# A change to a kernel

A Trainium2 kernel in raw Bass. Each change is traced through the code before it is run; then its result is given, and at the end why.

## The inputs

From the reference program:

~~~python
D_MODEL = 1024
BATCH = 1
SEQ = 512
DEPTH = 1
CONV_W = D_MODEL // 2
N_HEADS = 8
HEAD_DIM = (D_MODEL - CONV_W) // N_HEADS
ATTN_W = N_HEADS * HEAD_DIM
IN_COLS = 3 * CONV_W + 3 * ATTN_W
CONV_K = 3
D_FF = 2816
PLE_DIM = 256
DILATED_PAIRS = ((128, 1), (512, 4), (2048, 16))
BLOCK = 128
EPS = 1e-6
MIX_WIDTH = D_MODEL
A_HEADS = 4
A_DV = MIX_WIDTH // 2 // A_HEADS
A_DK = A_DV // 2
B_HEADS = 4
B_DV = MIX_WIDTH // 2 // B_HEADS
B_DK = B_DV // 2
A_QK = A_HEADS * A_DK
A_V = A_HEADS * A_DV
B_QK = B_HEADS * B_DK
B_V = B_HEADS * B_DV
GLA_RANK = 16
GLA_GATE_TEMP = 16.0
CONV_W_2 = 3
CHUNK = 64
IN_WIDTHS = (2 * A_QK, A_V, A_V, 4 * A_HEADS, B_QK, B_QK, B_V, B_V, 2 * GLA_RANK)
IN_COLS_2 = 2 * A_QK + A_V + A_V + 4 * A_HEADS + B_QK + B_QK + B_V + B_V + 2 * GLA_RANK
_drawn_inputs = setup_inputs
def setup_inputs(seed=0):
    out = dict(first_inputs(seed))
    for name, value in second_inputs(seed + 1).items():
        if name != "x":
            out[name + "_2"] = value
    return out
def setup_inputs(seed=0):
    import zlib
    import numpy as np
    out = dict(_drawn_inputs(seed))
    spreads = {}
    factors = {'conv_b': 7.12,
     'ffn_conv_b': 8.0,
     'g_ple': 6.096,
     'mlstm_conv_b_2': 4.954,
     'mlstm_norm_2': 3.201,
     'gla_b_2': 34.865,
     'ffn_conv_b_2': 6.084,
     'gla_norm_2': 5.644}
    for name, (base, spread) in spreads.items():
        noise = np.random.default_rng([zlib.crc32(name.encode()), seed]).standard_normal(out[name].shape)
        drawn = base * np.exp(spread * noise) if base else spread * noise
        out[name] = __import__('jax').numpy.asarray(drawn.astype(out[name].dtype))
    for name, factor in factors.items():
        out[name] = (out[name] * factor).astype(out[name].dtype)
    return out
~~~

## The kernel

This version passes the check below. Parts that the changes do not touch are left out, as marked.

~~~python
from contextlib import ExitStack
import concourse.bass as bass
from concourse import mybir
F32 = mybir.dt.float32
F32R = mybir.dt.float32r
ALU = mybir.AluOpType
ACT = mybir.ActivationFunctionType
P = 128
T = 512
NT = T // P
D = 1024
DK = D // P
DFF = 2816
FC = DFF // P
CW = 512
CK = CW // P
H1 = 8
HD = 64
H2 = 4
DV = 128
UW = 8 * P
NS = 4
# ... lines 23 to 37 left out
NPRM = _param_columns()
class Stage:
    def __init__(self, sem, base):
        self.sem = sem
        self.base = base
UNITS = {}
def _unit_table():
# ... lines 45 to 51 stand in the diff
    return at
NU = _unit_table()
DOWN_TILES = (6, 6, 5, 5)
def tokens(j, n=1):
    return slice(j * P, (j + n) * P)
def build(nc, dram, out, stop=None):
    ctx = ExitStack()
    with ctx:
        base = [(nc.sbuf_base + 63) // 64 * 64]
        def put(name, shape, dt, at=None):
            size = 4
            for s in shape[1:]:
                size *= s
            if at is None:
                at = base[0]
                base[0] += (size + 31) // 32 * 32
            return nc.alloc_sbuf_tensor_at(name, shape, dt, offset=at)
        KB = 1024
        X = put("X", [P, DK, T], F32)
# ... lines 71 to 73 left out
        A_at = base[0]
# ... lines 75 to 77 left out
        WH = put("WH", [P, NS, UW], F32R)
        WL = put("WL", [P, NS, UW], F32R)
        TMP_at = base[0]
        TMP = put("TMP", [P, 4, T], F32)
# ... lines 82 to 84 left out
        RS = put("RS", [P, T], F32)
        PRM = put("PRM", [P, NPRM], F32)
        CST = put("CST", [P, 3, P], F32)
        COL = put("COL", [P, 256], F32)
        assert base[0] <= nc.sbuf_usable_end, (base[0], nc.sbuf_usable_end)
        IDENT, INVD, BONE = (CST[:, i, :] for i in range(3))
        YH = put("YH", [P, DK, T], F32R, S_at)
        YL = put("YL", [P, DK, T], F32R, S_at + 16 * KB)
# ... lines 93 to 100 left out
        RC = COL[:, 252:256]
# ... lines 102 to 108 left out
        GH = put("GH", [P, DK, T], F32R, S_at)
        GL = put("GL", [P, DK, T], F32R, S_at + 16 * KB)
        R = S_at + 32 * KB
        VB = put("VB", [P, NT, CW], F32, R)
        YB = put("YB", [P, H2, T], F32, R + 8 * KB)
        AO = put("AO", [P, NT, CW], F32, R + 16 * KB)
        Q2 = put("Q2", [P, 2, T], F32, R + 24 * KB)
        K2 = put("K2", [P, 2, T], F32, R + 28 * KB)
        XG = put("XG", [P, 2, T], F32, R + 32 * KB)
        SA = put("SA", [P, 2, T], F32, R + 36 * KB)
        QB = put("QB", [P, 2, T], F32, R + 40 * KB)
        KB_ = put("KB", [P, 2, T], F32, R + 44 * KB)
        LM = put("LM", [P, 8 * P], F32, R + 48 * KB)
        AK = put("AK", [P, 2, T], F32, R + 52 * KB)
# ... lines 123 to 131 stand in the diff
        MIX = put("MIX", [P, DK, T], F32, S_at + 32 * KB)
        MIX2 = put("MIX2", [P, DK, T], F32, A_at)
        PS = ctx.enter_context(nc.psum_tensor("PS", [P, 8, T], F32))
        pb = [PS[:, i, :] for i in range(8)]
        def sem(name):
            return ctx.enter_context(nc.semaphore(name))
        def prm(name, i=0, rows=slice(0, P)):
            return PRM[rows, PCOLS[name] + i:PCOLS[name] + i + 1]
# ... lines 140 to 161 left out
        BSS, MSS, DN, NRM = COL[:, 128:144], COL[:, 144:160], COL[:, 164:172], COL[:, 172:204]
        CUM = (XG[:, 0, :], XG[:, 1, :], YB[:, 2, :], YB[:, 3, :])
        GATE = ((TMP[:, 2, :], TMP[:, 3, :]), (TMP[:, 0, :], TMP[:, 1, :]),
# ... lines 165 to 168 left out
        EPS_C, EPS64_C, ONE_C = prm("eps", 0), prm("eps", 1), prm("eps", 2)
        s_raw = [sem(f"s_raw{i}") for i in range(NS)]
        s_hi = sem("s_hi")
        s_split = sem("s_split")
        s_used = sem("s_used")
# ... lines 174 to 196 left out
        FS = {"ffn": {}, "ffn2": {}}
        for w in ("pad", "t1", "ta", "t3", "act", "up", "h", "sh", "sl"):
            s_chunk = sem(f"s_ffn_{w}")
            FS["ffn"][w], FS["ffn2"][w] = Stage(s_chunk, 0), Stage(s_chunk, FC)
        s_pin, s_ph, s_pl, s_pgt, s_sg, s_pm, s_ppj, s_pp = (
            sem(f"s_{w}") for w in ("pin", "ph", "pl", "pgt", "sg", "pm", "ppj", "pp"))
# ... lines 203 to 208 stand in the diff
        SBANK = (1, 6)
        PBANK = (2, 3, 7, 1)
        s_mix, s_mix2, s_bcc = sem("s_mix"), sem("s_mix2"), sem("s_bcc")
        (s_sel, s_row, s_rw8, s_gabs, s_stk, s_stt, s_cols, s_dup, s_kqf, s_gpr, s_lax, s_la, s_xg, s_lm) = (
            sem(f"s_{w}") for w in ("sel", "row", "rw8", "gabs", "stk", "stt", "cols", "dup", "kqf", "gpr", "lax",
                                      "la", "xg", "lm"))
        s_vb, s_aof, s_dd, s_ee, s_lv, s_gs, s_gb, s_sad, s_sao, s_go, s_oc, s_ybq = (
            sem(f"s_{w}") for w in ("vb", "aof", "dd", "ee", "lv", "gs", "gb", "sad", "sao", "go", "oc", "ybq"))
        s_apad, s_a1, s_a3, s_aqk, s_br, s_va, s_zero = (
            sem(f"s_{w}") for w in ("apad", "a1", "a3", "aqk", "br", "va", "zero"))
        s_bc, s_ms2, s_ad, s_w, s_sw, s_mo, s_hb, s_hf, s_hst, s_gn, s_y2, s_y2t, s_y2h, s_y2l = (
# ... lines 220 to 222 left out
        LIMIT = {"mixer1": UNITS["ffn"][0], "block1": UNITS["bva"][0]}.get(stop, NU)
# ... lines 224 to 237 left out
        def each_unit(eng, step, start=0, limit=LIMIT):
            for u0, iters, widths in runs(start, limit):
                n = len(widths)
                first = 1 if u0 == 0 or iters == 1 else 0
                if first:
                    for j in range(n):
                        step(u0, 0, n, j, widths[j])
                    if u0 == 0 and eng.engine == nc.sync.engine:
                        eng.dma_start(BT[:], dram["bias"]).then_inc(s_bt, 16)
                if iters > first:
                    with eng.Fori(first, iters) as i:
                        for j in range(n):
                            step(u0, i, n, j, widths[j])
        @block.sync
        def _(sp):
            for k in range(0, DK, 2):
                sp.dma_start(X[:, k:k + 2, :], dram["x"][:, k:k + 2, :]).then_inc(s_xin[k // 2], 16)
# ... lines 255 to 257 left out
            def load(u0, i, n, j, width):
                slot = (u0 + j) % NS
                wait(sp, s_split, i, n, u0 + j - NS + 1)
                if isinstance(i, int):
                    src = dram["w"][u0 + j + n * i, :, 0:width]
                else:
                    src = dram["w"][bass.ds(i * n + (u0 + j), 1), :, 0:width].rearrange("o p w -> p (o w)")
                sp.dma_start(RAW[:, slot, 0:width], src).then_inc(s_raw[slot], 16)
            each_unit(sp, load)
            last = {"mixer1": "ffn", "block1": "mix2"}.get(stop, "fpost")
            for k in range(DK):
                ge(sp, s_x[last], k + 1)
                sp.dma_start(out[:, k, :], X[:, k, :]).then_inc(s_out, 16)
            sp.wait_ge(s_out, 16 * DK)
        @block.gpsimd
        def _(pool):
            def split(u0, i, n, j, width):
                slot = (u0 + j) % NS
                wait(pool, s_used, i, n, u0 + j - NS + 1)
                wait(pool, s_raw[slot], i, 16 * n // NS, 16 * ((u0 + j) // NS + 1))
                nc.gpsimd.tensor_scalar(WH[:, slot, 0:width], RAW[:, slot, 0:width], 1.0, 1.0, ALU.mult, ALU.mult).then_inc(s_hi, 1)
                wait(pool, s_hi, i, n, u0 + j + 1)
                nc.gpsimd.tensor_tensor(WL[:, slot, 0:width], RAW[:, slot, 0:width],
                                        WH[:, slot, 0:width].bitcast(F32), ALU.subtract).then_inc(s_split, 1)
# ... lines 282 to 290 left out
            pool.wait_ge(s_used, UNITS["bva"][0])
# ... lines 292 to 294 left out
            def distance(h, l):
# ... lines 296 to 304 left out
                ref = x[:, :, b - 1:b].to_broadcast([P, T // (2 * b), 2 * b])
                nc.gpsimd.tensor_tensor(DIST[g % 3].rearrange("p (n w) -> p n w", w=2 * b), x, ref,
                                        ALU.subtract).then_inc(s_dd, 1)
            split_unit("ao", 0)
            split_unit("ao", 1)
            for l in range(NL):
                distance(0, l)
                if l == 2 or l == 5:
# ... lines 313 to 319 stand in the diff
                    split_unit(*u)
                for l in range(3, NL):
# ... lines 322 to 328 stand in the diff
                for m in tiles:
                    nc.gpsimd.tensor_tensor(mix[:, m, :], mix[:, m, :], RS[:], ALU.mult).then_inc(s_mn, 1)
            over_rms("post", MIX, s_mix, range(DK))
            each_unit(pool, split, UNITS["ffn2"][0] + NS, NU)
            over_rms("fpost", MIX2, s_mix2, range(OWN, DK))
        @block.tensor
        def _(pe):
            def mm3(o, lh, ll, rh, rl, start, stop):
                nc.tensor.matmul(o, lh, rh, start=start, stop=False)
                nc.tensor.matmul(o, lh, rl, start=False, stop=False)
                return nc.tensor.matmul(o, ll, rh, start=False, stop=stop)
            def ready(u):
                pe.wait_ge(s_split, u + 1)
            def col_tiles(u, slots, tiles, o, hi, lo, each=None, start=True, stop=True):
                s = u % NS
                for n, k in zip(slots, tiles):
                    if each is not None:
                        ge(pe, each, k + 1)
                    c = tokens(n)
                    ins = mm3(o, WH[:, s, c], WL[:, s, c], hi[:, k, :], lo[:, k, :],
                              start and n == slots[0], stop and n == slots[-1])
                return ins
            def col_unit(u, o, hi, lo, each=None):
                return col_tiles(u, range(DK), range(DK), o, hi, lo, each)
            def side_by_side(u0, banks, hi, lo, each, middle):
                for n in range(len(banks)):
                    ready(u0 + n)
                for k in range(DK):
                    ge(pe, each, k + 1)
                    for n, b in enumerate(banks):
# ... lines 359 to 361 left out
                        if k == DK - 1:
                            ins.then_inc(s_used, 1)
                            if n == 1:
                                middle()
            def row_unit(u, n, hi, lo, banks=4, each=None):
                s = u % NS
                if each is not None:
                    ge(pe, each, 2 * n + 2)
                for t in range(NT):
                    for kk in range(2):
                        k = 2 * n + kk
                        c = slice(kk * T, (kk + 1) * T)
                        ins = mm3(pb[banks + t], hi[:, k, tokens(t)], lo[:, k, tokens(t)], WH[:, s, c], WL[:, s, c],
                                  k == 0, k == DK - 1)
                return ins
# ... lines 377 to 385 left out
            u0 = UNITS["qk"][0]
# ... lines 387 to 470 left out
            def out_projection(name, each, free):
                for m in range(DK):
                    u = UNITS[name][0] + m
                    ready(u)
                    if m >= 2:
                        ge(pe, free, m - 1)
                    col_unit(u, pb[m % 2], YH, YL, each if m == 0 else None).then_inc(s_used, 1)
# ... lines 478 to 481 left out
            def ffn(f, norm, down, free):
                S, u0 = FS[f], UNITS[f][0]
# ... lines 484 to 497 left out
                u0 = UNITS[down][0]
# ... lines 499 to 572 left out
            for n in range(4):
                u = UNITS["ao"][0] + n
                ready(u)
                row_unit(u, n, GH, GL).then_inc(s_used, 1)
# ... lines 577 to 581 left out
            def level_step(h, j):
# ... lines 583 to 590 left out
                if n >= 2:
                    pe.wait_ge(s_sad, n - 1)
# ... lines 593 to 604 left out
            def mix_step(h, j):
                n = NT * h + j
                pe.wait_ge(s_sad, n + 1)
# ... lines 608 to 618 left out
            for h in range(H2):
                if h == 1:
                    pe.wait_ge(s_gr, H2)
                    key_query_units(1, 4)
                if h >= 2:
                    for m in range(2 * h - 4, 2 * h - 2):
                        u = UNITS["aqk"][0] + m
                        ready(u)
                        if m < 2:
                            pe.wait_ge(s_dup, 4)
                        else:
                            pe.wait_ge(s_apad, m - 1)
                        col_unit(u, pb[4 + m % 2], GH, GL).then_inc(s_used, 1)
                for j in range(NT + 1):
                    if j < NT:
# ... lines 634 to 649 stand in the diff
            def lstm_scores(n):
                h, j = divmod(n, NT)
                hp, ht = (h % 2) * HD, h // 2
                if j == 0:
                    if h == 0:
                        pe.wait_ge(s_zero, 32)
                        pe.wait_ge(s_sad, 4 * NT)
                        pe.wait_ge(s_sao, 4 * NT)
                    else:
                        pe.wait_ge(s_bcc, 2 * h)
# ... lines 660 to 664 left out
                if n == 0:
                    pe.wait_ge(s_aqk, 4)
                    pe.wait_ge(s_oc, H2)
                if n >= 2:
                    pe.wait_ge(s_sw, 2 * (n - 1))
                nc.tensor.matmul(pb[2 + n % 2], AK[hp:hp + HD, ht, tokens(j)], AQ[hp:hp + HD, ht, :],
                                 start=True, stop=True).then_inc(s_ms2, 1)
            def lstm_mix(n):
                h, j = divmod(n, NT)
# ... lines 674 to 680 stand in the diff
                    for i in tiles:
                        m = NT * d + i
                        first = j == (0 if d == 0 else i) and m % 3 == 0
# ... lines 684 to 704 stand in the diff
            statistic("fpost")
        @block.scalar
        def _(act):
            n_ac = [0]
            def link(ins):
                n_ac[0] += 1
                ins.then_inc(s_ac, 1)
                act.wait_ge(s_ac, n_ac[0])
            A = nc.scalar.activation
            def norm_tile(n, gain, i, per, j, hi, x=None, split=True):
                src = at(X, i, j, per) if x is None else x
                if split:
                    wait(act, s_x[n], i, per, j + 1)
                    A(at(hi, i, j, per), src, ACT.Copy, scale=prm_at(gain, 0, i, per, j)).then_inc(s_gh[n].sem, 1)
                wait(act, s_acc[n], i, per, j - 1)
                A(SQ[:, j % 2, :], src, ACT.Square).then_inc(s_sq[n].sem, 1)
            def norm_root(n, bank=6):
                ge(act, s_ms[n], 1)
                A(RS[:], pb[bank], ACT.Sqrt, bias=EPS_C).then_inc(s_sd[n].sem, 1)
            act.wait_ge(s_prm, 32)
            for k in range(DK):
                if k % 2 == 0:
                    act.wait_ge(s_xin[k // 2], 16)
                A(AH[:, k, :], X[:, k, :], ACT.Copy, scale=prm("g_mix", k)).then_inc(s_gh["mix"].sem, 1)
                if k >= 2:
                    ge(act, s_acc["mix"], k - 1)
                A(SQ[:, k % 2, :], X[:, k, :], ACT.Square).then_inc(s_sq["mix"].sem, 1)
            norm_root("mix")
            A(RC, pb[7][:, 0:NT], ACT.Sqrt, bias=EPS_C).then_inc(s_rcd, 1)
            def head_root(u):
                act.wait_ge(s_hms, u + 1)
                q = u < CK
                A(SC[:, u % 2, :], pb[2 + u % 2], ACT.Sqrt, bias=EPS64_C if q else EPS_C,
                  scale=1.0 if q else 1.0 / HD).then_inc(s_hsd, 1)
            for u in range(8):
# ... lines 740 to 742 left out
                A(TMP[:, 2 + u % 2, :], TMP[:, u % 2, :], ACT.Square).then_inc(s_zsq, 1)
# ... lines 744 to 750 left out
            act.wait_ge(s_used, UNITS["v"][0] + 4)
            for t in range(NT):
                A(V[:, t, :], pb[4 + t], ACT.Copy, scale=RC[:, t:t + 1]).then_inc(s_v, 1)
# ... lines 754 to 809 left out
            def ffn(f, norm, func, down):
                S = FS[f]
                norm_root(norm)
                def chunk(i, j):
                    wait(act, S["pad"], i, 2, j + 1)
                    wait(act, S["h"], i, 2, j - 1)
                    A(TMP[:, j, :], PAD[:, j, 0:T], ACT.Identity, bias=prm_at("fcb" + sfx, 0, i, 2, j),
                      scale=prm_at("fcw" + sfx, 0, i, 2, j)).then_inc(S["t1"].sem, 1)
# ... lines 818 to 827 left out
                u0 = UNITS[down][0]
# ... lines 829 to 893 left out
            def gate_exp(h):
                gate, log = GATE[h]
# ... lines 896 to 899 left out
                A(log, log, ACT.Exp, scale=-1.0).then_inc(s_gx, 1)
            def gate_log(h):
                act.wait_ge(s_gx, h + 1)
                A(GATE[h][1], GATE[h][1], ACT.Ln, bias=ONE_C).then_inc(s_lax, 1)
            gate_exp(0)
            gate_exp(1)
            A(ROW[2], ROW[2], ACT.Ln, bias=ONE_C[rows]).then_inc(s_rw8, 1)
# ... lines 907 to 909 left out
            act.wait_ge(s_used, UNITS["bvb"][0] + 2)
            for t in range(NT):
                A(VB[:, t, :], pb[4 + t], ACT.Copy, scale=RC[:, t:t + 1]).then_inc(s_vb, 1)
# ... lines 913 to 917 left out
            def decay_step(h, l):
# ... lines 919 to 922 left out
                A(d[:, :, 1, :], d[:, :, 1, :], ACT.Exp, scale=1.0 / 16.0).then_inc(s_ee, 1)
            def conv_pair(m):
                dst = (AQ if m < 2 else AK)[:, m % 2, :]
                act.wait_ge(s_apad, m + 1)
                A(dst, PAD[:, 0, 0:T], ACT.Identity, bias=prm("mcb", m), scale=prm("mcw", m)).then_inc(s_a1, 1)
                act.wait_ge(s_a3, m + 1)
                A(dst, dst, ACT.Silu).then_inc(s_aqk, 1)
            def head_out(h):
                act.wait_ge(s_go, NT * (h + 1))
                act.wait_ge(s_lv, NL * min(h + 1, H2))
                A(YB[:, h, :], pb[3], ACT.Copy).then_inc(s_oc, 1)
            for h in range(H2):
# ... lines 935 to 938 left out
                if h == 0:
                    gate_columns()
                    act.wait_ge(s_used, UNITS["ao"][0] + 4)
                    for t in range(NT):
                        A(AO[:, t, :], pb[4 + t], ACT.Sigmoid, scale=RC[:, t:t + 1]).then_inc(s_aof, 1)
# ... lines 944 to 946 left out
                for j in range(NT):
# ... lines 948 to 957 left out
                    if j == 3 and h < H2 - 1:
                        for l in range(3):
                            decay_step(h + 1, l)
                    act.wait_ge(s_gb, n + 1)
                    if n >= 2:
                        act.wait_ge(s_go, n - 1)
                    parts = [c for c in (slice(0, j * P), slice((j + 1) * P, T)) if c.stop > c.start]
                    for c in parts:
# ... lines 966 to 985 stand in the diff
                    if j == 0:
                        act.wait_ge(s_bc, h + 1)
                        act.wait_ge(s_ybq, 1)
                        if h:
                            act.wait_ge(s_ad, 2 * n)
                            act.wait_ge(s_w, 2 * n)
                        for d in range(2):
                            A(TMP[:, 2 + d, :], pb[d], ACT.Copy).then_inc(s_bcc, 1)
                        act.wait_ge(s_bcc, 2 * h + 2)
                    for d in range(2):
                        c = CG[:, j, d, h + H2 * d:h + H2 * d + 1]
                        act.wait_ge(s_ad, 2 * n + d + 1)
                        off = slice((j + 1) * P, T) if d == 0 else slice(0, j * P)
                        if off.stop > off.start:
                            A(WT[:, n % 2, d, off], TMP[:, 2 + d, off], ACT.Exp, bias=c)
# ... lines 1001 to 1023 stand in the diff
            norm_root("fpost")
        @block.vector
        def _(dve):
            V_ = nc.vector
            n_vc = [0]
            def link(ins):
                n_vc[0] += 1
                ins.then_inc(s_vc, 1)
                dve.wait_ge(s_vc, n_vc[0])
# ... lines 1033 to 1037 left out
            def add_square(n, i, per, j):
# ... lines 1039 to 1041 left out
                else:
                    wait(dve, s_acc[n], i, per, j)
                    V_.tensor_tensor(ACC[:], ACC[:], SQ[:, j % 2, :], ALU.add).then_inc(s_acc[n].sem, 1)
            def norm_reciprocal(n, columns=0):
                ge(dve, s_sd[n], 1)
                V_.reciprocal(RS[:], RS[:]).then_inc(s_rs[n].sem, 1)
                ge(dve, s_rs[n], 1)
                if columns:
                    dve.wait_ge(s_rcd, columns)
                    V_.reciprocal(RC, RC).then_inc(s_rc, 1)
# ... lines 1052 to 1058 left out
            def normed(u):
# ... lines 1060 to 1062 left out
                V_.scalar_tensor_tensor((QT if u < CK else KT)[:, u % CK, :], TMP[:, u % 2, :],
                                        prm("qg" if u < CK else "kg"), r, ALU.mult, ALU.mult).then_inc(s_qk, 1)
            for u in range(8):
                dve.wait_ge(s_used, gq + u + 1)
# ... lines 1067 to 1070 left out
                V_.tensor_tensor(TMP[:, u % 2, :], pb[u % 2], RS[:], ALU.mult).then_inc(s_z, 1)
# ... lines 1072 to 1074 left out
            def conv_c(j):
                dve.wait_ge(s_used, uc + 3 * j + 1)
                V_.tensor_tensor(TMP[:, 0, :], pb[(3 * j) % 2], RS[:], ALU.mult).then_inc(s_cuf, 1)
            def conv_x(j):
                dve.wait_ge(s_used, uc + 3 * j + 2)
                V_.tensor_tensor(TMP[:, 1, :], pb[(3 * j + 1) % 2], RS[:], ALU.mult).then_inc(s_cuf, 1)
                dve.wait_ge(s_cuf, 3 * j + 2)
                V_.tensor_tensor(PAD[:, 0, 2:T + 2], TMP[:, 0, :], TMP[:, 1, :], ALU.mult).then_inc(s_cx, 1)
            def conv_b(j):
# ... lines 1084 to 1087 left out
                dve.wait_ge(s_used, uc + 3 * j + 3)
                V_.tensor_tensor(t, t, pb[(3 * j + 2) % 2], ALU.mult).then_inc(s_cuf, 1)
                dve.wait_ge(s_cuf, 3 * j + 3)
                V_.tensor_tensor(YC[:, j, :], t, RS[:], ALU.mult).then_inc(s_yc, 1)
# ... lines 1092 to 1160 left out
            def ffn(f, norm, down):
                S, u0 = FS[f], UNITS[f][0]
# ... lines 1163 to 1196 left out
                u0 = UNITS[down][0]
# ... lines 1198 to 1255 left out
            V_.tensor_tensor(BRV, BRV, MB, ALU.add).then_inc(s_gabs, 1)
            def projected(pair, bank):
                for n in range(2):
                    dve.wait_ge(s_used, UNITS[f"kq{pair}"][0] + n + 1)
                    V_.tensor_tensor(KQ[pair][n], pb[bank + n], RS[:], ALU.mult).then_inc(s_dup, 1)
            def cumulated(h):
                dve.wait_ge(s_lax, h + 1)
                gate, L = GATE[h]
# ... lines 1264 to 1266 left out
                V_.tensor_tensor_scan(CUM[h][HD:P, 1:T], L[HD:P, 0:T - 1], L[HD:P, 0:T - 1], 0.0,
                                      ALU.add, ALU.min).then_inc(s_xg, 1)
# ... lines 1269 to 1288 left out
            def conv_tile(m):
                dve.wait_ge(s_used, UNITS["aqk"][0] + m + 1)
                if m:
                    dve.wait_ge(s_a3, m)
                V_.tensor_tensor(PAD[:, 0, 1:T + 1], pb[4 + m % 2], RS[:], ALU.mult).then_inc(s_apad, 1)
                dst = (AQ if m < 2 else AK)[:, m % 2, :]
                dve.wait_ge(s_apad, m + 1)
# ... lines 1296 to 1298 left out
                V_.scalar_tensor_tensor(dst, PAD[:, 0, 2:T + 2], prm("mcw", 8 + m), dst,
                                        ALU.mult, ALU.add).then_inc(s_a3, 1)
            masked = TMP[:, 0:2, :].rearrange("p a (l c) -> p (a l) c", c=P)
            for h in range(H2):
# ... lines 1303 to 1305 left out
                if h == 1:
                    cumulated(2)
                    cumulated(3)
                    dve.wait_ge(s_xg, H2)
# ... lines 1310 to 1313 left out
                for j in range(NT):
                    n = NT * h + j
                    dve.wait_ge(s_gs, n + 1)
                    if n >= 2:
                        dve.wait_ge(s_go, n - 1)
                    link(V_.tensor_tensor(masked, PS[:, SBANK[n % 2]:SBANK[n % 2] + 2, :].rearrange(
                                              "p a (l c) -> p (a l) c", c=P),
                                          LM.rearrange("p (l c) -> p l c", c=P), ALU.mult))
# ... lines 1322 to 1351 stand in the diff
                h, j = divmod(n, NT)
                if j == 0:
                    dve.wait_ge(s_bcc, 2 * h + 2)
                if n >= 2:
                    dve.wait_ge(s_mo, n - 1)
                for d in range(2):
                    c = CG[:, j, d, h + H2 * d:h + H2 * d + 1]
                    V_.scalar_tensor_tensor(WT[:, n % 2, d, tokens(j)], TMP[:, 2 + d, tokens(j)], c, NEG[:, d, :],
                                            ALU.add, ALU.add).then_inc(s_ad, 1)
            def weighted(n):
                j = n % NT
                dve.wait_ge(s_ms2, n + 1)
                for d in range(2):
                    dve.wait_ge(s_w, 2 * n + d + 1)
                    c = slice(j * P, T) if d == 0 else slice(0, (j + 1) * P)
                    w = WT[:, n % 2, d, c]
# ... lines 1368 to 1379 stand in the diff
                link(ins)
# ... lines 1381 to 1407 stand in the diff
            for m in range(DK):
                dve.wait_ge(s_mn, m + 1)
                V_.tensor_tensor(X[:, m, :], X[:, m, :], MIX[:, m, :], ALU.add).then_inc(s_x["ffn2"].sem, 1)
                if m:
                    low("ffn2", "fpre2", (m - 1) // 2, 2, (m - 1) % 2, AH, AL)
                    add_square("ffn2", (m - 1) // 2, 2, (m - 1) % 2)
            low("ffn2", "fpre2", 3, 2, 1, AH, AL)
            add_square("ffn2", 3, 2, 1)
            ffn("ffn2", "ffn2", "down2")
            norm_reciprocal("fpost")
            dve.wait_ge(s_mix2, DK)
            for m in range(DK):
# ... lines 1420 to 1423 left out
                V_.tensor_tensor(X[:, m, :], X[:, m, :], MIX2[:, m, :], ALU.add).then_inc(s_x["fpost"].sem, 1)
def _masks(np):
# ... lines 1426 to 1434 left out
    bias = (log[:, None] - slopes[None, :, None] * np.maximum(dist, 0)[:, None]).astype(np.float32)
# ... lines 1436 to 1446 left out
def _column_units(np, w):
    k, c = w.shape
    return w.reshape(k // P, P, c // P, P).transpose(2, 1, 0, 3).reshape(c // P, P, k)
def _row_units(np, w):
    return w.reshape(4, 2, P, T).transpose(0, 2, 1, 3).reshape(4, P, 2 * T)
# ... lines 1452 to 1460 left out
def _layout(np, a):
# ... lines 1462 to 1464 left out
    conv = np.stack([_column_units(np, x) for x in (cc, cx, cb)], axis=1).reshape(12, P, UW)
    gate_up = lambda x, y: np.stack([_column_units(np, x), _column_units(np, y)], axis=1).reshape(2 * FC, P, UW)
    proj = _column_units(np, g("w_ple_proj")).reshape(2, 4, P, 2 * P).transpose(0, 2, 1, 3).reshape(2, P, UW)
    o = np.cumsum([0, 512, 512, 512, 16, 256, 256, 512, 512, 32])
    aqk, av, ao, ag, bq, bk, bv, br, blr = (w2[:, o[i]:o[i + 1]] for i in range(9))
    small = np.zeros((D, P), w2.dtype)
    small[:, 0:4], small[:, 4:8] = ag[:, 0:4], ag[:, 8:12]
    small[:, 32:36], small[:, 36:40] = ag[:, 4:8], ag[:, 12:16]
    small[:, 64:96] = blr
    ubk, ubq, ubv = _column_units(np, bk), _column_units(np, bq), _row_units(np, bv)
    w = np.concatenate([
# ... lines 1476 to 1482 stand in the diff
        gw[16 * d:16 * d + 16, :, d] = g("gla_w2_2")[d].reshape(16, H2, HD)
    prm = np.zeros((P, NPRM), np.float32)
    def put(name, v, rows=slice(0, P)):
        prm[rows, PCOLS[name]:PCOLS[name] + v.shape[1]] = v
    cols = lambda v: v.reshape(-1, P).T
    taps = lambda v: np.concatenate([cols(x) for x in v], axis=1)
    put("eps", np.repeat(np.array([[EPS, HD * EPS, 1.0, 0.0]], np.float32), P, axis=0))
    for name, src in (("g_mix", "g_mix"), ("g_ffn", "g_ffn"), ("g_ple", "g_ple"), ("pre2", "norm_mix_pre_2"),
                      ("post2", "norm_mix_post_2"), ("fpre2", "norm_ffn_pre_2"), ("fpost2", "norm_ffn_post_2"),
                      ("g_oc", "g_out_conv"), ("g_oa", "g_out_attn"), ("cb", "conv_b"), ("mcb", "mlstm_conv_b_2"),
                      ("fcb", "ffn_conv_b"), ("fcb2", "ffn_conv_b_2"), ("mnorm", "mlstm_norm_2"),
                      ("gnorm", "gla_norm_2")):
        put(name, cols(g(src).reshape(-1)))
    for name, src in (("cw", "conv_w"), ("mcw", "mlstm_conv_w_2"), ("fcw", "ffn_conv_w"), ("fcw2", "ffn_conv_w_2")):
# ... lines 1497 to 1504 left out
def kernel(**inputs):
# ... lines 1506 to 1509 left out
    w, gw, prm = _layout(np, a)
    consts, bias, masks, sel, neg = _masks(np)
# ... lines 1512 to 1516 left out
    dram = {k: nc.dram_tensor(f"in_{k}", v.shape, F32, kind="ExternalInput").ap() for k, v in arrays.items()}
# ... lines 1518 to 1522 left out
~~~

## The check

Each version is built for the chip and then run in the instruction-level simulator with its race detector on. The run must end, and the outputs must be finite and agree with the reference within bounds. A version can fail by a data race, a semaphore race, a deadlock, NaN or inf, wrong values, a read of memory that it has not written, or a refusal by the build. The simulator fills memory that was never written with NaN and refuses most reads of bytes that still belong to an earlier tile. The race detector takes semaphore waits and drains, with what follows from them, as order. Queue order serves between TensorE's matmuls and transposes, except in the row-tile case below; on another engine it does not order a compute instruction's write after an earlier compute instruction's read, whatever the distance. It also counts as data races, when nothing orders them, two engines on one PSUM bank and 32-partition quadrant, reads included; two matmuls from different row tiles of one tiling mode into one bank and quadrant; and two Pool instructions in which different Q7 cores both read or both write the same 16 partitions, the cores being counted from each operand's start partition. A wait on an engine's compute instruction covers its earlier compute instructions. Most reads of SBUF or PSUM bytes last written under another tensor's name are refused, padding included.

## Change 1, to the kernel above

~~~diff
--- before.py
+++ after.py
@@ -45,7 +45,7 @@
     at = 0
     for name, n in (("qk", 8), ("v", 4), ("conv", 12), ("wo", 8), ("ffn", 2 * FC), ("down", 32),
                     ("pproj", 2), ("pgate", 8),
-                    ("bva", 2), ("small", 1), ("bvb", 2), ("kq0", 2), ("ao", 4), ("kq1", 2), ("aqk", 4), ("br", 4), ("av", 4),
+                    ("bva", 2), ("small", 1), ("bvb", 2), ("kq0", 2), ("ao", 4), ("kq1", 2), ("aqk", 4), ("av", 4), ("br", 4),
                     ("wo2", 8), ("ffn2", 2 * FC), ("down2", 32)):
         UNITS[name] = (at, n)
         at += n
@@ -123,9 +123,10 @@
         QS = put("QS", [P, 7, T], F32, A_at)
         KS = put("KS", [P, 7, T], F32, A_at + 14 * KB)
         AQ = put("AQ", [P, 2, T], F32, A_at + 28 * KB)
-        BR = put("BR", [P, NT, CW], F32, A_at)
+        BR = put("BR", [P, H2, T], F32, A_at)
         VA = put("VA", [P, NT, H2, DV + 1], F32, A_at + 8 * KB)
-        YM = put("YM", [P, NT, CW], F32, R + 24 * KB)
+        NUM = put("NUM", [P, 2 * NT, DV + 1], F32, A_at + 17 * KB)
+        YM = put("YM", [P, H2, T], F32, R + 24 * KB)
         SEL = put("SEL", [P, 8 * P], F32, R + 48 * KB)
         NEG = put("NEG", [P, 2, P], F32, R + 32 * KB)
         WT = put("WT", [P, 2, 2, T], F32, R + 36 * KB)
@@ -203,6 +204,11 @@
         DIST = (TMP[:, 2, :], TMP[:, 3, :], ACC[:])
         s_gr = sem("s_gr")
         s_gx = sem("s_gx")
+        s_brr, s_bsr, s_ym, s_yg = sem("s_brr"), sem("s_bsr"), sem("s_ym"), sem("s_yg")
+        s_num = sem("s_num")
+        s_ybr = sem("s_ybr")
+        s_y2p = sem("s_y2p")
+        TBANK = (7, 0, 1, 7, 0, 1, 7, 4)
         s_mn = sem("s_mn")
         OWN = 3
         s_lz = sem("s_lz")
@@ -313,7 +319,7 @@
                     split_unit("ao", 2 + l // 5)
             for h, first, second in ((1, (("kq1", 0), ("kq1", 1), ("aqk", 0)), (("aqk", 1), ("aqk", 2))),
                                      (2, (("aqk", 3),), ()),
-                                     (3, (("br", 0), ("br", 1)), (("br", 2), ("br", 3)))):
+                                     (3, (("av", 0), ("av", 1)), (("av", 2), ("av", 3)))):
                 for l in range(3):
                     distance(h, l)
                 for u in first:
@@ -322,7 +328,17 @@
                     distance(h, l)
                 for u in second:
                     split_unit(*u)
-            each_unit(pool, split, UNITS["av"][0], UNITS["ffn2"][0] + NS)
+            pool.wait_ge(s_bsr, 1)
+            for h in range(H2):
+                y = YB[:, h, :].rearrange("p (i c) -> p i c", i=NT)
+                r = BSS[:, NT * h:NT * h + NT].rearrange("p (i o) -> p i o", o=1).to_broadcast([P, NT, DV])
+                nc.gpsimd.tensor_tensor(y, y, r, ALU.mult).then_inc(s_ybr, 1)
+            each_unit(pool, split, UNITS["br"][0], UNITS["wo2"][0] + NS)
+            for m in range(H2):
+                pool.wait_ge(s_y2h, m + 1)
+                nc.gpsimd.tensor_tensor(YL[:, H2 + m, :], BR[:, m, :], YH[:, H2 + m, :].bitcast(F32),
+                                        ALU.subtract).then_inc(s_y2p, 1)
+            each_unit(pool, split, UNITS["wo2"][0] + NS, UNITS["ffn2"][0] + NS)
             def over_rms(n, mix, done, tiles):
                 ge(pool, s_rs[n], 1)
                 pool.wait_ge(done, DK)
@@ -634,16 +650,12 @@
                         level_step(h, j)
                     if j:
                         mix_step(h, j - 1)
-            for name, done in (("br", None), ("av", s_br)):
-                for n in range(4):
-                    u = UNITS[name][0] + n
-                    ready(u)
-                    if n == 0:
-                        pe.wait_ge(s_apad, 4)
-                        pe.wait_ge(s_sad, NT * H2)
-                        if done is not None:
-                            pe.wait_ge(done, NT)
-                    row_unit(u, n, GH, GL).then_inc(s_used, 1)
+            pe.wait_ge(s_apad, 4)
+            pe.wait_ge(s_sad, NT * H2)
+            for n in range(4):
+                u = UNITS["av"][0] + n
+                ready(u)
+                row_unit(u, n, GH, GL).then_inc(s_used, 1)
             def state_bank(d, i):
                 n = NT * d + i
                 return PS[:, 4 + n // 3, (n % 3) * (DV + 1):(n % 3 + 1) * (DV + 1)]
@@ -674,7 +686,7 @@
                 if n == 0:
                     pe.wait_ge(s_va, NT + 1)
                 if j == 0 and h:
-                    pe.wait_ge(s_hf, h)
+                    pe.wait_ge(s_num, h)
                 for d in range(2):
                     pe.wait_ge(s_sw, 2 * n + d + 1)
                     tiles = range(j, NT) if d == 0 else range(0, j + 1)
@@ -684,21 +696,71 @@
                         ins = nc.tensor.matmul(state_bank(d, i), WT[:, n % 2, d, tokens(i)], VA[:, j, h, :],
                                                start=first, stop=(j == NT - 1), skip_group_check=True)
                 ins.then_inc(s_mo, 1)
+            def output_gate(n):
+                m, third = divmod(n, 3)
+                u = UNITS["br"][0] + m
+                if third == 0:
+                    ready(u)
+                    if m:
+                        pe.wait_ge(s_brr, m)
+                    else:
+                        pe.wait_ge(s_va, NT + 1)
+                ks = (range(0, 3), range(3, 6), range(6, 8))[third]
+                ins = col_tiles(u, ks, ks, pb[7], GH, GL, start=(third == 0), stop=(third == 2))
+                if third == 2:
+                    ins.then_inc(s_used, 1)
+            def turn_output(n):
+                if n < H2:
+                    pe.wait_ge(s_ybr, n + 1)
+                else:
+                    pe.wait_ge(s_ym, n - H2 + 1)
+                if 3 <= n < 7:
+                    pe.wait_ge(s_yg, n - 2)
+                src = YB[:, n, :] if n < H2 else YM[:, n - H2, :]
+                for i in range(NT):
+                    ins = nc.tensor.transpose(pb[TBANK[n]][:, tokens(i)], src[:, tokens(i)], IDENT)
+                ins.then_inc(s_y2t, 1)
             for n in range(NT * H2 + 1):
                 if n < NT * H2:
                     lstm_scores(n)
+                if n < 3 * H2:
+                    output_gate(n)
+                elif n == 3 * H2 + 1:
+                    pe.wait_ge(s_brr, H2)
+                    pe.wait_ge(s_bcc, 2 * H2)
+                    for m in range(3):
+                        turn_output(m)
+                elif n == 3 * H2 + 2:
+                    turn_output(3)
+                elif n == 3 * H2 + 3:
+                    for m in range(4, 7):
+                        turn_output(m)
                 if n:
                     lstm_mix(n - 1)
-            pe.wait_ge(s_hf, H2)
-            pe.wait_ge(s_w, 2 * NT * H2)
-            for b in (4, 5, 6, 7, 0, 1, 2, 3):
-                pe.wait_ge(s_y2, 1 if b >= CK else 2)
-                for i in range(NT):
-                    src = YM[:, i, tokens(b)] if b < CK else YB[:, b - CK, tokens(i)]
-                    ins = nc.tensor.transpose(pb[b][:, tokens(i)], src, IDENT)
-                ins.then_inc(s_y2t, 1)
-            pe.wait_ge(s_y2l, DK)
-            out_projection("wo2", s_y2l, s_mix)
+            pe.wait_ge(s_sw, 2 * NT * H2)
+            pe.wait_ge(s_y2l, 2)
+            u0 = UNITS["wo2"][0]
+            order = (4, 5, 6, 7, 0, 1, 2, 3)
+            for n in range(NS):
+                ready(u0 + n)
+            for q, k in enumerate(order):
+                if q == 5:
+                    pe.wait_ge(s_num, H2)
+                    turn_output(7)
+                if k >= H2:
+                    pe.wait_ge(s_y2p, k - H2 + 1)
+                else:
+                    pe.wait_ge(s_y2l, k + 1)
+                for n in range(NS):
+                    s = (u0 + n) % NS
+                    ins = mm3(pb[n], WH[:, s, tokens(k)], WL[:, s, tokens(k)], YH[:, k, :], YL[:, k, :],
+                              q == 0, q == DK - 1)
+                    if q == DK - 1:
+                        ins.then_inc(s_used, 1)
+            for m in range(NS, DK):
+                ready(u0 + m)
+                pe.wait_ge(s_mix, m - NS + 1)
+                col_unit(u0 + m, pb[m % NS], YH, YL).then_inc(s_used, 1)
             statistic("post")
             ge(pe, s_sd["post"], 1)
             ffn("ffn2", "ffn2", "down2", s_mix2)
@@ -966,20 +1028,24 @@
                         ins = A(SA[:, j % 2, c], pb[0][:, c], ACT.Copy)
                     ins.then_inc(s_sao, 1)
             head_out(H2 - 1)
-            act.wait_ge(s_used, UNITS["br"][0] + 4)
-            for t in range(NT):
-                A(BR[:, t, :], pb[4 + t], ACT.Silu, scale=RC[:, t:t + 1]).then_inc(s_br, 1)
             act.wait_ge(s_sad, 4 * NT)
             act.wait_ge(s_lv, 36)
             act.dma_start(SEL[:], dram["selectors"]).then_inc(s_zero, 16)
             act.dma_start(NEG[:], dram["negmask"]).then_inc(s_zero, 16)
             act.wait_ge(s_ybq, 1)
-            link(A(BSS, BSS, ACT.Sqrt, bias=EPS_C, scale=1.0 / DV))
-            A(BSS, BSS, ACT.Copy).then_inc(s_gn, 1)
+            A(BSS, BSS, ACT.Sqrt, bias=EPS_C, scale=1.0 / DV).then_inc(s_gn, 1)
             act.wait_ge(s_used, UNITS["av"][0] + 4)
             for t in range(NT):
                 A(VA[:, t, :, 0:DV], pb[4 + t].rearrange("p (h c) -> p h c", h=H2), ACT.Copy,
                   scale=RC[:, t:t + 1]).then_inc(s_va, 1)
+            def high_gated(heads):
+                for m in heads:
+                    act.wait_ge(s_yg, m + 1)
+                    A(YH[:, H2 + m, :], BR[:, m, :], ACT.Copy).then_inc(s_y2h, 1)
+            def high_turned(heads):
+                for m in heads:
+                    act.wait_ge(s_y2t, H2 + m + 1)
+                    A(YH[:, m, :], pb[TBANK[H2 + m]], ACT.Copy, scale=prm("mnorm", m)).then_inc(s_y2h, 1)
             for n in range(NT * H2 + 1):
                 if n < NT * H2:
                     h, j = divmod(n, NT)
@@ -1001,23 +1067,37 @@
                         A(WT[:, n % 2, d, tokens(j)], WT[:, n % 2, d, tokens(j)], ACT.Exp).then_inc(s_w, 1)
                 if n and n % NT == 0:
                     h = n // NT - 1
+                    act.wait_ge(s_mo, n)
+                    if h:
+                        act.wait_ge(s_hf, h)
+                    for b, c in ((0, 3), (1, 3), (2, 2)):
+                        ins = A(NUM[:, 3 * b:3 * b + c, :].rearrange("p q c -> p (q c)"),
+                                PS[:, 4 + b, 0:c * (DV + 1)], ACT.Copy)
+                    ins.then_inc(s_num, 1)
+                    act.wait_ge(s_num, h + 1)
                     act.wait_ge(s_hb, h + 1)
                     for i in range(NT):
                         m = NT + i
-                        bank = PS[:, 4 + m // 3, (m % 3) * (DV + 1):(m % 3) * (DV + 1) + DV]
-                        ins = A(TMP[:, h % 2, tokens(i)], bank, ACT.Copy, scale=DN[:, m:m + 1])
+                        ins = A(TMP[:, h % 2, tokens(i)], NUM[:, m, 0:DV], ACT.Copy, scale=DN[:, m:m + 1])
                     ins.then_inc(s_hst, 1)
-            act.wait_ge(s_ybq, 2)
-            link(A(MSS, MSS, ACT.Sqrt, bias=EPS_C, scale=1.0 / DV))
-            A(MSS, MSS, ACT.Copy).then_inc(s_gn, 1)
-            for n, b in enumerate((4, 5, 6, 7, 0, 1, 2, 3)):
-                act.wait_ge(s_y2t, n + 1)
-                A(YH[:, b, :], pb[b], ACT.Copy, scale=prm("mnorm" if b < CK else "gnorm", b % CK)
-                  ).then_inc(s_y2h, 1)
+                if n == 3 * H2 + 1:
+                    act.wait_ge(s_brr, H2)
+                    for m in range(H2):
+                        A(BR[:, m, :], BR[:, m, :], ACT.Silu).then_inc(s_br, 1)
+                    act.wait_ge(s_ybq, 2)
+                    A(MSS[:, 0:3 * NT], MSS[:, 0:3 * NT], ACT.Sqrt, bias=EPS_C, scale=1.0 / DV).then_inc(s_gn, 1)
+                if n == 3 * H2 + 2:
+                    high_gated(range(0, 3))
+                if n == 3 * H2 + 3:
+                    high_gated(range(3, 4))
+                    high_turned(range(0, 3))
+            act.wait_ge(s_ybq, 3)
+            A(MSS[:, 3 * NT:], MSS[:, 3 * NT:], ACT.Sqrt, bias=EPS_C, scale=1.0 / DV).then_inc(s_gn, 1)
+            high_turned(range(3, 4))
             for m in range(DK):
                 act.wait_ge(s_used, UNITS["wo2"][0] + m + 1)
-                norm_tile("post", None, m // 2, 2, m % 2, None, x=pb[m % 2], split=False)
-                A(MIX[:, m, :], pb[m % 2], ACT.Copy, scale=prm("post2", m)).then_inc(s_mix, 1)
+                norm_tile("post", None, m // 2, 2, m % 2, None, x=pb[m % NS], split=False)
+                A(MIX[:, m, :], pb[m % NS], ACT.Copy, scale=prm("post2", m)).then_inc(s_mix, 1)
             norm_root("post")
             x_tiles("ffn2", "fpre2", AH)
             ffn("ffn2", "ffn2", ACT.Gelu_apprx_tanh, "down2")
@@ -1322,30 +1402,26 @@
                     V_.tensor_reduce(SA[:, j % 2, tokens(j)], masked.rearrange("p l c -> p c l"),
                                      mybir.AxisListType.X, ALU.add).then_inc(s_sad, 1)
                     dve.wait_ge(s_sad, n + 1)
-            def head_squares(y, sums):
+            def head_squares(y, h, sums, scratch):
+                link(V_.tensor_tensor(scratch, y[:, h, :], y[:, h, :], ALU.mult))
+                return V_.tensor_reduce(sums[:, NT * h:NT * h + NT], scratch.rearrange("p (i c) -> p i c", i=NT),
+                                        mybir.AxisListType.X, ALU.add)
+            def gated(h):
                 for i in range(NT):
-                    link(V_.tensor_tensor(TMP[:, 2, :], y[:, i, :], y[:, i, :], ALU.mult))
-                    ins = V_.tensor_reduce(sums[:, H2 * i:H2 * i + H2],
-                                           TMP[:, 2, :].rearrange("p (h c) -> p h c", h=H2),
-                                           mybir.AxisListType.X, ALU.add)
-                    if i < NT - 1:
-                        link(ins)
-                ins.then_inc(s_ybq, 1)
-            def gated(y, r, gate, by_head):
-                for i in range(NT):
-                    for h in range(H2):
-                        c = slice(h * DV, (h + 1) * DV)
-                        g, v = (H2 * h + i, y[:, h, tokens(i)]) if by_head else (H2 * i + h, y[:, i, c])
-                        ins = V_.scalar_tensor_tensor(v, v, r[:, g:g + 1], gate[:, i, c], ALU.mult, ALU.mult)
-                ins.then_inc(s_y2, 1)
+                    ins = V_.scalar_tensor_tensor(YM[:, h, tokens(i)], YM[:, h, tokens(i)],
+                                                  MSS[:, NT * h + i:NT * h + i + 1], AO[:, i, tokens(h)],
+                                                  ALU.mult, ALU.mult)
+                ins.then_inc(s_ym, 1)
             dve.wait_ge(s_oc, H2)
-            head_squares(YB, BSS)
+            for h in range(H2):
+                ins = head_squares(YB, h, BSS, TMP[:, 2, :])
+                if h < H2 - 1:
+                    link(ins)
+            ins.then_inc(s_ybq, 1)
             dve.wait_ge(s_gs, 4 * NT)
             V_.memset(VA[:, :, :, DV:DV + 1], 1.0).then_inc(s_va, 1)
             dve.wait_ge(s_gn, 1)
-            link(V_.reciprocal(BSS, BSS))
-            dve.wait_ge(s_br, NT)
-            gated(YB, BSS, BR, True)
+            V_.reciprocal(BSS, BSS).then_inc(s_bsr, 1)
             dve.wait_ge(s_zero, 32)
             dve.wait_ge(s_go, 4 * NT)
             def exponents(n):
@@ -1368,12 +1444,9 @@
                     V_.scalar_tensor_tensor(w, pb[2 + n % 2][:, c], 0.125, w, ALU.mult, ALU.mult
                                             ).then_inc(s_sw, 1)
             def state_out(h):
-                dve.wait_ge(s_mo, NT * (h + 1))
-                for b, c in ((0, 3), (1, 3), (2, 2)):
-                    v = PS[:, 4 + b, 0:c * (DV + 1)].rearrange("p (q c) -> p q c", c=DV + 1)
-                    ins = V_.tensor_copy(DN[:, 3 * b:3 * b + c], v[:, :, DV])
-                link(ins)
-                link(V_.scalar_tensor_tensor(DN, DN, -1.0, DN, ALU.mult, ALU.max))
+                dve.wait_ge(s_num, h + 1)
+                den = NUM[:, :, DV]
+                link(V_.scalar_tensor_tensor(DN, den, -1.0, den, ALU.mult, ALU.max))
                 for d in range(2):
                     m = DN[:, NT * d:NT * d + NT]
                     ins = V_.tensor_tensor(m, m, CG[:, :, 2 + d, h + H2 * d], ALU.max)
@@ -1381,27 +1454,51 @@
                 V_.reciprocal(DN, DN).then_inc(s_hb, 1)
                 dve.wait_ge(s_hst, h + 1)
                 for i in range(NT):
-                    bank = PS[:, 4 + i // 3, (i % 3) * (DV + 1):(i % 3) * (DV + 1) + DV]
-                    ins = V_.scalar_tensor_tensor(YM[:, i, h * DV:(h + 1) * DV], bank, DN[:, i:i + 1],
+                    ins = V_.scalar_tensor_tensor(YM[:, h, tokens(i)], NUM[:, i, 0:DV], DN[:, i:i + 1],
                                                   TMP[:, h % 2, tokens(i)], ALU.mult, ALU.add)
                 ins.then_inc(s_hf, 1)
                 dve.wait_ge(s_hf, h + 1)
+                ins = head_squares(YM, h, MSS, TMP[:, h % 2, :])
+                if h >= 2:
+                    ins.then_inc(s_ybq, 1)
+            def gate_read(m):
+                dve.wait_ge(s_used, UNITS["br"][0] + m + 1)
+                V_.tensor_tensor(BR[:, m, :], pb[7], RS[:], ALU.mult).then_inc(s_brr, 1)
+            def yb_gated(heads):
+                for m in heads:
+                    dve.wait_ge(s_y2t, m + 1)
+                    dve.wait_ge(s_br, H2)
+                    V_.scalar_tensor_tensor(BR[:, m, :], pb[TBANK[m]], prm("gnorm", m), BR[:, m, :],
+                                            ALU.mult, ALU.mult).then_inc(s_yg, 1)
+            def low_turned(heads):
+                for m in heads:
+                    dve.wait_ge(s_y2h, H2 + m + 1)
+                    V_.scalar_tensor_tensor(YL[:, m, :], pb[TBANK[H2 + m]], prm("mnorm", m),
+                                            YH[:, m, :].bitcast(F32), ALU.mult, ALU.subtract).then_inc(s_y2l, 1)
             for n in range(NT * H2 + 1):
+                if n and n % 3 == 0 and n <= 3 * H2:
+                    gate_read(n // 3 - 1)
                 if n < NT * H2:
                     exponents(n)
                 if n:
                     weighted(n - 1)
                     if n % NT == 0:
                         state_out(n // NT - 1)
+                if n == 3 * H2 + 1:
+                    yb_gated(range(0, 3))
+                if n == 3 * H2 + 2:
+                    yb_gated(range(3, 4))
+                    dve.wait_ge(s_gn, 2)
+                    link(V_.reciprocal(MSS[:, 0:3 * NT], MSS[:, 0:3 * NT]))
+                    for h in range(3):
+                        gated(h)
+                if n == 3 * H2 + 3:
+                    low_turned(range(0, 3))
             V_.memset(PAD[:, 1, 0:1], 0.0)
-            head_squares(YM, MSS)
-            dve.wait_ge(s_gn, 2)
-            link(V_.reciprocal(MSS, MSS))
-            gated(YM, MSS, AO, False)
-            for n, b in enumerate((4, 5, 6, 7, 0, 1, 2, 3)):
-                dve.wait_ge(s_y2h, n + 1)
-                V_.scalar_tensor_tensor(YL[:, b, :], pb[b], prm("mnorm" if b < CK else "gnorm", b % CK),
-                                        YH[:, b, :].bitcast(F32), ALU.mult, ALU.subtract).then_inc(s_y2l, 1)
+            dve.wait_ge(s_gn, 3)
+            link(V_.reciprocal(MSS[:, 3 * NT:], MSS[:, 3 * NT:]))
+            gated(3)
+            low_turned(range(3, 4))
             for m in range(DK):
                 add_square("post", m // 2, 2, m % 2)
             norm_reciprocal("post")
@@ -1476,7 +1573,7 @@
         _column_units(np, wq), _column_units(np, wk), _row_units(np, wv), conv, _column_units(np, g("w_out")),
         gate_up(g("w_gate"), g("w_up")), _down_units(np, g("w_down")), proj, _column_units(np, g("w_ple_gate")),
         ubv[0:2], _column_units(np, small), ubv[2:4], ubk[0:1], ubq[0:1], _row_units(np, ao), ubk[1:2], ubq[1:2],
-        _column_units(np, aqk), _row_units(np, br), _row_units(np, av), _column_units(np, g("w_out_2")),
+        _column_units(np, aqk), _row_units(np, av), _column_units(np, br), _column_units(np, g("w_out_2")),
         gate_up(g("ffn_w_gate_2"), g("ffn_w_up_2")), _down_units(np, g("ffn_w_down_2"))], axis=0)
     gw = np.zeros((32, H2, 2, HD), w2.dtype)
     for d in range(2):
~~~

### Trace

1. Hunks in order.
 - Unit table: "av" now precedes "br"; `_layout` and the last hunk's `_column_units(np, br)` follow.
 - Buffers: BR and YM become [P, H2, T]; NUM is new at A_at+17 KB.
 - Semaphores: s_brr, s_bsr, s_ym, s_yg, s_num, s_ybr, s_y2p; TBANK.
 - Pool: head 3 splits av; YB is scaled by BSS; br and four wo2 units are split; YL[:, 4..7] is computed; then the remaining units.
 - PE: av only before the loop; `output_gate` in bank 7; `turn_output`; wo2 with four units side by side in banks 0-3, then the rest.
 - ACT: BSS root, NUM copies, Silu on BR, MSS root in two parts, YH copies.
 - DVE: per-head squares, `gate_read`, `yb_gated`, `gated`, `low_turned`, state_out from NUM.

2. Layout. BR takes 4·512·4 = 8192 bytes at A_at. VA takes 4·4·129·4 = 8256 bytes from 8 KB, ending at 16448 < 17408. NUM takes 8·129·4 = 4128 bytes, ending at 21536. AQ begins at 28 KB, so NUM is clear of it. QS spans A_at to 14 KB and KS 14 to 28 KB, so BR, VA and NUM all overlay QS/KS. Their last readers are GLA matmuls (level steps). VA was written in that place before; BR's first write now comes from DVE in `gate_read`, after s_used for br, which PE increments after the GLA matmuls. PE completion is in program order per the Trainium skill's TensorE page, so this closes. NUM is written by ACT after s_mo, later still. NUM columns 0..128 for all eight q are written by three copies (3+3+2) before any read.

3. Units and slots. br has 4 units and wo2 8; the swap of two four-unit groups keeps slot residues. br is now column units with 1024 columns, `UW` wide; the row units are 2·512 = 1024 wide also. The `_unit_table` count stays. `runs` may group by width; that code is left out, but widths are equal. The Pool order is av 0..3 in head 3, then br 0..3 and wo2 0..3, then wo2 4.. onward to ffn2+4. `each_unit(pool, split, br, wo2+NS)` covers 8 units, and the next call the rest. All units are covered once.

4. Does the Pool's wait deadlock against PE? Pool after av waits s_bsr≥1, which DVE raises after s_gn≥1. ACT raises that after s_ybq≥1, s_zero DMAs not needed to complete, s_sad 16, s_lv 36. DVE raises s_ybq after s_oc≥4. DVE then waits s_gs 16 and performs the memset. None needs br. Good. Split of br0 needs s_used ≥ (br0 − 3), that is av unit 0 used. PE uses av after s_apad 4 and s_sad 16. Closes. wo2 n needs br n used; wo2 0..3 wait until `output_gate` finishes br 0..3 at n = 2, 5, 8, 11. Then Pool waits s_y2h for heads, then splits wo2 4+ as s_used frees.

5. PE prelude. av uses pb[4..7] with GLA finished. Banks 4..7 were last read by DVE for aqk (s_apad 4 covers it) and by DVE/ACT in GLA: SBANK = (1,6) covers banks 1, 2, 6, 7, read by `masked` before s_sad. This closes. `lstm_scores(0)` waits s_zero 32, s_aqk 4, s_oc 4, then writes pb[2], pb[3] (n=1). Bank 3 was read by head_out: s_oc covers. Banks 0 and 1 are written by left-out lines; before h=0 s_sao 16 and s_sad 16 are awaited.

6. `output_gate`: n=0 waits s_va ≥ NT+1 = 5, all four VA copies plus the memset, so bank 7's av reading by ACT is over. Thirds: `range(0,3)`, `range(3,6)`, `range(6,8)`. Inside `col_tiles`, `start and n == slots[0]` starts only k=0; stop is only k=7. `mm3` has start on its first matmul alone. Slots = k tiles, matching column-unit layout (`c = tokens(n)`). Between the thirds, other matmuls go to other banks, so has_written in bank 7 survives. Does state bank use 7? `4 + n // 3` with n ≤ 7 gives banks 4, 5, 6. Good. Third 0 of m=1 at n=3 waits s_brr ≥ 1: DVE `gate_read(0)` at its n=3 iteration start, after weighted(1) at n=2. That needs lstm_scores(1) and s_used of br0 (PE n=2). PE at n=3 runs lstm_scores(3) first, which waits s_sw ≥ 2·2 = 4, weighted(0),(1): DVE by n=2. Closes. `gate_read(3)` is at DVE n=12; PE n=11 finishes br3. Before PE n=11 `output_gate`, scores(11) waits s_sw 20 (weighted 9, at DVE n=10). Fine.

7. Does DVE n=12 `state_out(2)` deadlock? DVE n=12: gate_read(3), exponents(12) with h=3, j=0: waits s_bcc ≥ 8 and s_mo ≥ 11. s_bcc 8 comes from ACT at n=12: needs s_bc ≥ 4 (PE lstm_scores(12), waiting s_bcc ≥ 6), s_ad 24 and s_w 24. PE reaches scores(12) after lstm_mix(10) in iteration 11. s_mo 11 is lstm_mix(10), done in iteration 11. Then PE n=12: scores(12) waits s_sw 22 (weighted 10, DVE n=11), then no output_gate since 12 < 12 is false, and 12 is not 13; lstm_mix(11) waits s_sw 24 (weighted 11, DVE n=12 after exponents(12)). DVE's weighted(11) needs s_ms2 12 and s_w 24. Then state_out(2) waits s_num ≥ 3, which ACT does after s_mo 12. ACT n=12 block: first j=0 part, exps after s_ad 26 (exponents 12), then the NUM copies after s_mo 12 and s_hf ≥ 2, raising s_num 3. Then it waits s_hb 3 from DVE and so on. PE n=13: scores(13) waits s_sw 24, then `output_gate` not taken, the 3·H2+1 = 13 branch.

8. PE n=13: waits s_brr 4 (DVE n=12 start, passed), s_bcc 8, then turn_output(0..2) into pb[7], pb[0], pb[1] from YB: s_ybr n+1. Bank 7 free by s_brr. Banks 0,1 were read by ACT into TMP[2+d]; s_bcc 8 covers both. lstm_mix(12) follows, j=0, h=3, waits s_num ≥ 3. s_num 3 is already reachable. Then s_sw 26: DVE weighted(12) at its n=13, needs s_ms2 13. Fine.
 Here `transpose` writes F32 with IDENT; one region per slice, fine.

9. ACT n=13: exps wait s_ad 28 (exponents(13), DVE n=13, which first must finish state_out(2): needs s_hst 3 from ACT n=12, done before). Then s_brr 4, Silu on BR in place, s_br to 4, then s_ybq ≥ 3? The code has s_ybq ≥ 2. DVE raises s_ybq in `state_out` for h≥2: at h=2 (value 2). Heads 0 and 1 squares are earlier on DVE. Good. MSS[:, 0:12] root, s_gn 2. The diag Exp at n=13 precedes. DVE n=13: exponents(13), weighted(12), then yb_gated(0..2): waits s_y2t 1..3 and s_br 4. ACT reaches Silu without needing weighted. PE turn_output(0..2) precedes lstm_mix(12). No cycle. weighted(12) before yb_gated needs scores(12) only. Good.

10. PE n=14: scores(14) waits s_sw 26; turn_output(3): s_ybr 4, s_yg ≥ 1 into bank 7. s_yg 1 is yb_gated(0), DVE n=13. Bank 7 read is over. DVE yb_gated(3) at n=14. ACT n=14: `high_gated(range(0,3))` waits s_yg 1..3; writes YH[4..6], s_y2h 1..3. DVE n=14: exponents(14) waits s_mo 13 (PE n=13 lstm_mix(12)); weighted(13) needs s_ms2 14 and s_w 28 (ACT n=13). yb_gated(3) waits s_y2t 4: PE n=14. Then s_gn 2, reciprocal linked, gated(0..2) reads MSS[4h+i], AO[:, i, tokens(h)], raising s_ym 1..3. AO's layout is [token, channel]: YM[:, h, tokens(i)] is token tile i's head h, matched to AO columns of h. Good.

11. PE n=15: scores(15) waits s_sw 28; turn_output(4..6): s_ym 1..3, s_yg ≥ 2, 3, 4. Banks TBANK[4..6] = 0, 1, 7. Bank 0 last read by yb_gated(1) (TBANK[1]=0): s_yg 2. Bank 1: yb_gated(2), s_yg 3. Bank 7: yb_gated(3), s_yg 4. All match. lstm_mix(14) waits s_sw 30: weighted(14), DVE n=15, before low_turned. ACT n=15: exps, high_gated(3) (s_yg 4) then high_turned(0..2): waits s_y2t 5..7; s_y2h reaches 7. DVE n=15 low_turned(0..2) waits s_y2h 5..7; s_y2l 1..3. ACT and DVE both read bank 0: ACT read, then DVE after s_y2h. Ordered.

12. n=16: DVE weighted(15) needs s_ms2 16, s_w 32, gives s_sw 32; state_out(3) waits s_num 4. PE n=16: lstm_mix(15), then the wo2 stage. ACT n=16 copies NUM after s_mo 16 and s_hf 3. Does the NUM write for h race with DVE reads of the previous NUM? s_hf h covers state_out(h−1)'s final reads; ACT's own TMP reads of NUM are earlier ACT instructions, and `act.wait_ge(s_hf, h)` follows DVE waiting s_hst h, whose increment is on the last copy and covers earlier ones. Closed transitively. DN's rewrite at state_out(h) waits s_num h+1, implying the same. DN memory: `in1` den strided, DN 2-D [P,8] and den [P,8]. Legal.

13. TMP[:, h%2] now serves as squares scratch after s_hf h+1. link orders the mul; the reduce of heads 0, 1 carries no increment. Next write to TMP[:, 0] is ACT at state h=2, after s_hb 3, incremented by DVE later than reduce(0), which covers it. For h=1 to 3 likewise: s_hb 4. The MSS read by ACT after s_ybq 2 covers reduces 0..2. MSS[12:16] by reduce(3), s_ybq 3. TMP[:, 2] scratch for YB: within one head link precedes reduce; between heads link(ins). TMP[:, 2]'s later ACT write waits s_ybq 1. Prior TMP[:, 2] users (Pool DIST[0], s_dd; its reads on ACT/DVE) go as before, with s_oc ≥ 4 implying s_lv.

14. YM is at R+24 KB to R+32 KB, over Q2 and K2. First write in state_out(0). Q2/K2 readers belong to GLA, finished. YM is fully written per head. Race: gated(h) writes YM[h] in place; MSS squares read YM earlier on DVE. "On another engine it does not order a write after an earlier read": head_squares(2)'s mult was linked; heads 0..2 all linked. Good. MSS reciprocal in place after ACT root by s_gn 2, link. ACT's root in place reads MSS written by DVE, s_ybq. For gated(3), final squares were linked too; the reduce reads scratch TMP[:, 1].
 The scratch `TMP[:, h%2]` write follows the DVE read of it in the YM instruction: `dve.wait_ge(s_hf, h + 1)` orders it.

15. YH at S_at, 16 KB, overlays GH at S_at; YL overlays GL. ACT writes YH[:, 4..6] at n=14 while `output_gate` reads GH, GL. s_yg ≥ 1 came after s_y2t, after PE's br reads in program order. So GH/GL are idle by then. YL by Pool: waits s_y2h 1. Closes. The name-read rule: YH written before read, each k: checked. YL[4+m] by Pool uses BR written by DVE yb_gated: Pool waits s_y2h m+1, and ACT waited s_yg m+1; transitive. Pool cores: same start partition, so no cross-core conflict. YL in F32R output, Pool tensor_tensor SBUF only: legal. WL is made the same way.

16. YB by Pool: in-place with a broadcast in1 of BSS; needs s_bsr. YB squares were read by DVE before s_bsr. head_out wrote YB, s_oc → s_ybq → s_gn → s_bsr. YB[:, 2], [:, 3] held CUM earlier; overwritten in place since. BSS index 4h+i matches head_squares. Column range 128..143. Broadcast [P,4,128] with stride 0: the `to_broadcast` form already appears in `distance`.

17. wo2. PE after n=16 waits s_sw 32 (frees banks 2, 3), s_y2l 2. Banks 0, 1: TBANK[4]=0, TBANK[5]=1 read by ACT high_turned(0),(1) and DVE low_turned(0),(1): s_y2l 2 closes. Bank 7 is not written by wo2. Order 4,5,6,7,0 then q=5: s_num 4, turn_output(7): s_ym 4, bank 4. Banks 4..6 have been copied by ACT to NUM. s_num 4 on the last copy covers earlier ones. DVE state_out reads NUM only. `statistic("post")`'s bank is left out; norm_root uses bank 6, free by s_num.
 Does s_ym 4 depend on wo2? DVE: state_out(3), then s_gn 3, ACT after s_ybq 3. No. k=1, s_y2l 2; k=2, s_y2l 3; k=3, s_y2l 4 after turn_output(7). Need YH ready: DVE's s_y2l follows s_y2h. k=4..7: s_y2p.
 ready(u0+n), n to 3: Pool splits wo2 0..3 before the s_y2h waits. Needs s_used of br 0..3: done. No cycle. The banks open four groups at once, each in its own bank.

18. wo2 tail: m=4..7 wait s_mix m−3, pb[m%4]; s_mix is raised after Square and Copy on the same bank by ACT; the copy's completion covers the earlier Square. norm_tile SQ handling uses s_acc with same indexes. ACT used `wait s_used wo2+m+1`; the four increments come in order n. Any accumulating wait on YH/YL in the tail? Covered by q loop. MIX overlays S_at+32 KB = R, i.e. 16 KB, VB and YB (R to R+16 KB). ACT writes MIX[:, 0] at R (VB, GLA done); MIX[:, 4..7] over YB, whose transposes precede on PE. Closed. SQ's location is left out; it was used as before, and WT and NEG are at R+32 and R+36 KB. AO is read by gated(3) at R+16 KB: does MIX extend to it? MIX takes 8·2048 = 16 KB, so R to R+16 KB. Clear.

19. SEL at R+48 KB overlays LM, loaded after s_sad 16; unchanged. BR position in ACT: Silu after s_brr 4. BR writes by DVE yb_gated wait s_br 4. `gate_read` uses RS, per-token along free dim, and BR is [channel, token], matching YB^T? YB[:, h, tokens(i)] holds token rows by channels; the transpose gives channels by tokens, multiplied by BR[:, m, :], gnorm per channel. Correct. RS still holds the pre2 norm: its next overwrite is norm_root("post"), later. `prm("gnorm", m)` had been applied by 4 columns; same.

20. PSUM conflicts per bank: gate_read reads bank 7 while PE writes other banks. `statistic` and av: VA copies by ACT of banks 4..7; lstm_mix(0) waits s_va 5. Fine. s_y2l order for wait ≥ 2: single raiser DVE. s_gn: one raiser ACT. s_ybq: DVE. s_ac/s_vc link counts stay consistent since `link` on each engine counts its own calls. In `dve` BSS reciprocal no longer linked, no later DVE use. s_ms2 and s_w semantics untouched; dropping PE's `s_w` wait is covered by s_sw 32.
 Does bank 0 or 1 get written by the h=3 selector matmul while turned? Those were at n=12, before 13. Closed. ACT's table switches affect only time. ACT `A(BSS...)` in place once; s_gn suffices.

21. PAD[:, 1, 0:1] memset and weighted(15) remain. Added semaphores number seven; s_hf, s_y2 still declared. The semaphore total cannot be counted from printed lines. `stop="block1"` uses UNITS["bva"], unchanged. A simple check on DVE PSUM inputs: yb_gated and low_turned take one PSUM tensor each, with scalars in SBUF. The ACT NUM copy has [P, 387] both sides, within one bank.

22. Forecast: no printed line fails. The riskiest access is reuse of banks 0, 1 and 7 for transposes during the LSTM loop; `pe.wait_ge(s_yg, n - 2)`, `s_brr` H2 and `s_bcc` 2·H2 close it. Residual doubt lies in left-out lines (`link` users, semaphore total). A pass is expected.

Verdict before the run: it passes the check (chance of passing: 82 in 100).

### Result

The version passed the check.

## Why change 1 passed

A near version failed with a data race:

~~~text
PsumBankConflict: PSUM bank conflict (core 0): PE WRITE(PS) and the earlier Activation READ(PS) both use PSUM bank 7, partitions 0-31, and nothing orders them: the earlier instruction is Activation instruction #429 and engine PE is only synchronized with Activation instructions through #428.
Prior Instruction I-5861 : ACT Activation out=[dt.float32@VA_97_set+1548:[[2064, 128], [129, 4], [1, 128]]] in=[dt.float32@PS_set+3584:[[4096, 128], [1, 512]], 0, dt.float32@COL_64_set+255:[[256, 128], [1, 1]], 0] func=ActivationFunctionType.Copy  update:S[s_va]++1
[cut]
~~~

From that version to this one:

~~~diff
--- before.py
+++ after.py
@@ -705,5 +705,5 @@
                         pe.wait_ge(s_brr, m)
                     else:
-                        pe.wait_ge(s_va, NT)
+                        pe.wait_ge(s_va, NT + 1)
                 ks = (range(0, 3), range(3, 6), range(6, 8))[third]
                 ins = col_tiles(u, ks, ks, pb[7], GH, GL, start=(third == 0), stop=(third == 2))
~~~

The riskiest place is bank 7 at `output_gate(0)`. `s_va` is raised by two engines: four ACT copies into VA, and once by DVE's `V_.memset(VA[:, :, :, DV:DV + 1], 1.0)`. The memset does not depend on the copies. A count of 4 can therefore be three copies plus the memset, with the copy of `pb[7]` (t = 3) still reading. `pe.wait_ge(s_va, NT + 1)` asks for 5, which only all five increments give, so bank 7 is free before the br matmuls write it.

The near version waits for `NT`. Its message shows this: the unordered read is ACT #429, from PS offset 3584 = 7·512 (bank 7), writing VA at 1548 = 3·516, so t = 3. PE is synchronized only through #428, likely the t = 2 copy.

Two rules decide it. A semaphore count orders only what every way of reaching it includes (code and message). The Trainium skill's PSUM page adds that engines sharing a bank and quadrant must be ordered. Later reuses of banks 7, 0 and 1, up to the first four wo2 units, are held by `s_brr`, `s_bcc`, `s_yg` and `s_y2l`.

On a chip. No chip run of this version is shown, and a pass in the simulator leaves that open.

The trace in hindsight. The forecast was right. Step 6 decided it: "all four VA copies plus the memset", a count of 5 that frees bank 7. Step 22 ranks the later transposes as riskiest, while the near run broke at the first br write to bank 7, the bank that av had used just before. Step 21 is false in "has [P, 387] both sides" for one copy: the third takes 2·129 = 258 columns; the first two take 387. Step 9 is false in "needs scores(12) only": `weighted(12)` also waits for s_w 26, which ACT raises at n=12, so no cycle follows. Step 18 swaps two places: NEG is at R+32 KB and WT at R+36 KB, both still clear of MIX. Steps 2, 18, 20 and 21 lean on left-out lines (GLA readers of QS/KS, the place of SQ, the selector matmuls, the semaphore total); the pass settles the first three for the simulator only.

To carry over. When a PSUM bank gets a new writer behind a semaphore that two engines raise, check that the awaited count cannot be reached without the last read of that bank.
